# A change to a kernel

A Trainium2 kernel in raw Bass. Each change is traced through the code before it is run; then its result is given, and at the end why.

## The inputs

From the reference program:

~~~python
D_MODEL = 1024
BATCH = 1
SEQ = 512
DEPTH = 1
HEAD_DIM = 64
RWKV_HEADS = D_MODEL // HEAD_DIM
RWKV_WIDTH = RWKV_HEADS * HEAD_DIM
DECAY_LORA = 64
AAA_LORA = 64
GATE_LORA = 160
RWKV_COLS = 3 * RWKV_WIDTH + DECAY_LORA + AAA_LORA + GATE_LORA
GN_EPS = 64e-5
ATTN_PAIRS = ((128, 1), (512, 4), (2048, 16))
ATTN_GROUPS = 3
ATTN_HEADS_PER_GROUP = 4
ATTN_HEADS = ATTN_GROUPS * ATTN_HEADS_PER_GROUP
ATTN_WIDTH = ATTN_HEADS * HEAD_DIM
N_BRANCHES = 2
IN_COLS = RWKV_COLS + 3 * ATTN_WIDTH + N_BRANCHES * D_MODEL
D_FF = 2816
RMS_EPS = 1e-6
NEG_INF = -1e30
DEPTH_2 = 2
CTX_LEN = 256
GRID_W = 64
Q_BLOCK = 128
ROPE_THETA = 10000.0
EPS = 1e-6
MLA_HEADS = 6
MLA_Q_RANK = 256
MLA_KV_RANK = 128
MLA_NOPE = 64
MLA_ROPE = 32
MLA_V = 64
MLA_WIDTH = MLA_HEADS * MLA_V
GQA_HEADS = 6
GQA_KV_HEADS = 2
GQA_HEAD_DIM = 64
GQA_WIDTH = GQA_HEADS * GQA_HEAD_DIM
CONV_CH = 256
CONV_K = 31
MIX_WIDTH = MLA_WIDTH + GQA_WIDTH + CONV_CH
L_MLA_KV = 0
L_MLA_KR = L_MLA_KV + MLA_KV_RANK
def setup_inputs(seed=0):
    out = dict(first_inputs(seed))
    for name, value in second_inputs(seed + 1).items():
        if name != "x":
            out[name + "_2"] = value
    return out
def setup_inputs(seed=0):
    import zlib
    import numpy as np
    out = dict(_drawn_inputs(seed))
    spreads = {}
    factors = {'b_gate': 4.732,
     'rwkv_w2': 8.0,
     'rwkv_a0': 5.392,
     'rwkv_ln_b': 8.0,
     'attn_q_norm': 8.0,
     'attn_k_norm': 8.0,
     'ctx_2': 7.542,
     'c_ctx_2': 2.899,
     'norm_w_2': 8.0,
     'b_mod_2': 6.935,
     'mla_q_norm_2': 8.0,
     'mla_w_uq_2': 3.855,
     'mla_kv_norm_2': 8.0,
     'gqa_q_norm_2': 8.0,
     'gqa_k_norm_2': 8.0,
     'conv_dw_b_2': 8.0,
     'conv_ln_w_2': 8.0,
     'conv_ln_b_2': 8.0,
     'conv_pw_b_2': 8.0}
    for name, (base, spread) in spreads.items():
        noise = np.random.default_rng([zlib.crc32(name.encode()), seed]).standard_normal(out[name].shape)
        drawn = base * np.exp(spread * noise) if base else spread * noise
        out[name] = __import__('jax').numpy.asarray(drawn.astype(out[name].dtype))
    for name, factor in factors.items():
        out[name] = (out[name] * factor).astype(out[name].dtype)
    return out
~~~

## The kernel

This version passes the check below. Parts that the changes do not touch are left out, as marked.

~~~python
from contextlib import ExitStack
import itertools
import numpy as np
import concourse.bass as bass
from concourse import mybir
F32 = mybir.dt.float32
F32R = mybir.dt.float32r
I32 = mybir.dt.int32
ACT = mybir.ActivationFunctionType
ALU = mybir.AluOpType
AX = mybir.AxisListType.X
P = 128
D = 1024
T = 512
TC = 256
TT = T + TC
KT = D // P
# ... lines 18 to 24 left out
RW_HEADS = D // HD
PAIRS = RW_HEADS // 2
W_LORA, A_LORA, G_LORA = 64, 64, 160
RW_COLS = 3 * D + W_LORA + A_LORA + G_LORA
# ... lines 29 to 44 left out
KB = TT // P
MOD_TILES = 3 * D // P
# ... lines 47 to 49 left out
FFN_OUT_LOOPS = KT // 2
LORA_BLOCKS = 3
ROUND_ORDER = "SSSSS" + 12 * "M" + "S"
ATT_BLOCKS = 3 * (AT_TILES - 2)
MERGE_BLOCKS = 4 * KT
OUT_BLOCKS = KT
WIN2 = ["ca0", "cg0", "ca1", "cg1", "mq0", "mq1", "mkv", "kr", "gk", "gv", "gq0", "gq1", "gq2"]
# ... lines 57 to 63 stand in the diff
for step in SMALL2:
    SMALL2_AT[step] = PW0
    PW0 += 2 if step[0] == "q" else 1
SMALL2_BLOCKS = -(-PW0 // UNITS)
PW0 = SMALL2_BLOCKS * UNITS
V0 = PW0 + 4
def columns():
    out, at = {}, 0
# ... lines 72 to 85 left out
COL = columns()
def rope_tables(dim):
    r = dim // 2
    half = r // 2
    freqs = (np.float32(ROPE_THETA) ** (-np.arange(half, dtype=np.float32) / np.float32(half))).astype(np.float32)
    t = np.arange(T)
    cos, sin, partner = np.zeros((dim, T), np.float32), np.zeros((dim, T), np.float32), np.zeros(dim, int)
    for d in range(dim):
        pos = (t // GRID_W if d < r else t % GRID_W).astype(np.float32)
        ang = pos * freqs[d % half]
        first = d % r < half
        cos[d] = np.cos(ang)
        sin[d] = np.sin(ang) * (-1 if first else 1)
        partner[d] = d + half if first else d - half
# ... lines 100 to 108 left out
    before = (s < c).astype(np.float32)
    upto = (s <= c).astype(np.float32)
    after = (s > c).astype(np.float32)
# ... lines 112 to 153 left out
class Steps:
    def __init__(self, counter, names, times=1):
        self.sem, self.base, self.names, self.times, self.next = counter.sem, counter.total, list(names), times, 0
        self.index = {n: k for k, n in enumerate(self.names)}
        assert len(self.index) == len(self.names)
        counter.total += len(self.names) * times
    def at(self, name, i=0):
        return self.sem, self.base + self.index[name] + 1 + i * len(self.names)
    def before(self, name, i):
        assert self.base + self.index[name] + 1 > len(self.names), "a wait below one"
# ... lines 164 to 166 left out
    def inc(self, name):
        assert self.names[self.next % len(self.names)] == name, (self.names[self.next % len(self.names)], name)
        self.next += 1
        return self.sem, 1
class Stage:
    def __init__(self, k, blocks, pe=(), act=(), dve=(), times=1):
        self.k, self.b0, self.times = k, k.blocks, times
        self.entry = {"pe": (k.pe.sem, k.pe.total), "act": (k.act.sem, k.act.total), "dve": (k.dve.sem, k.dve.total)}
        self.pe, self.act, self.dve = Steps(k.pe, pe, times), Steps(k.act, act, times), Steps(k.dve, dve, times)
        k.blocks += blocks * times
    def enter(self, eng, mine):
        for name, (sem, count) in self.entry.items():
            if count:
                eng.wait_ge(sem, count)
        if mine != "pe" and self.b0:
            eng.wait_ge(self.k.blocks_used, self.b0)
def block_kernel(nc, xT, ctxT, vec, square, first, levels, trig, lora, wstream, outT):
    nblocks = wstream.shape[0]
    with ExitStack() as ctx:
# ... lines 186 to 196 left out
        const_in, first_in, levels_in, lora_in, vec_in, ctx_in, trig_in, sin_in, out_done = (
            sem(n) for n in ("const_in", "first_in", "levels_in", "lora_in", "vec_in", "ctx_in", "trig_in", "sin_in", "out_done"))
        tensor_ready, vector_ready = sem("tensor_ready"), sem("vector_ready")
        filled = sem("filled")
        at = [-(-nc.sbuf_base // 64) * 64]
# ... lines 202 to 209 left out
        VEC = fixed("VEC", [P, COL["total"]])
# ... lines 211 to 214 left out
        at[0] = max(at[0], shared_at + 4 * SC["total"])
        TRIG = nc.alloc_sbuf_tensor_at("TRIG", [P, SC["total"]], F32, offset=shared_at)
        EPS, TABLE = fixed("EPS", [P, 2]), fixed("TABLE", [P, 2])
# ... lines 218 to 221 left out
        CROOT = 2 * KB + 2
        ROOTN = fixed("ROOTN", [P, CROOT + 2 * (TC // P)])
        MX2, NM2, DEN2 = (fixed(n, [P, 4 * KB]) for n in ("MX2", "NM2", "DEN2"))
        at[0] = -(-at[0] // 64) * 64
        arena0 = at[0]
        arena = nc.sbuf_usable_end - arena0
        def place(name, shape, offset, dt=F32):
            size = int(np.prod(shape[1:])) * 4
            assert offset + size <= arena, (name, offset + size, arena)
            return nc.alloc_sbuf_tensor_at(name, shape, dt, offset=arena0 + offset)
        class Area:
            def __init__(self, at):
                self.at = at
            def __call__(self, name, shape, dt=F32):
                t = place(name, shape, self.at, dt)
# ... lines 237 to 239 left out
        bank = [psum[i // 2][:, i % 2, :] for i in range(8)]
        two_banks = [psum[i][:, :, :].rearrange("p a n -> p (a n)") for i in range(4)]
        col = lambda name, i=0, rows=slice(0, P): VEC[rows, bass.ds(COL[name] + i, 1)]
        eye, ones, heads = SQC[:, 0:P], SQC[:, P:2 * P], SQC[:, 2 * P:3 * P]
        HALVES = slice(0, UNITS // 2 * P), slice(UNITS // 2 * P, UNITS * P)
        def round_block(act, q, i=0, nb=0):
# ... lines 246 to 248 left out
            for z, half in enumerate(HALVES):
                if q == 0 and z == 1:
                    act.wait_ge(second_in, 16)
                act.activation(WHI[:, q % 2, half], RAW[:, q % 2, half], ACT.Copy).then_inc(rounded, 1)
        def tile_of(t, slot, u, m=P):
            return t[:, slot, u * P:u * P + m]
        def product(pe, out, slot, units, hi, lo, last, ready=None, second=None):
            mm = None
            for n, (u, kt) in enumerate(units):
# ... lines 258 to 274 left out
        class Norm:
            def __init__(self, hf, *groups):
                self.hf, self.groups = hf, groups
                self.blocks = [(g, b) for g, grp in enumerate(groups) for b in range(grp[1] // P)]
                self.order = [(g, t) for t in range(KT) for g in range(len(groups))]
                dve = ["first", "both", "rstd"] + [f"h{g}_{t}" for g, t in self.order[:2]]
                for k_, (g, t) in enumerate(self.order):
                    dve += [f"lo{g}_{t}"] + [f"h{g2}_{t2}" for g2, t2 in self.order[k_ + 2:k_ + 3]]
                self.st = Stage(k, 0, ("early", "sum", "spread"), ["std"] + [f"hi{g}_{t}" for g, t in self.order], dve)
        TOKENS = [(0, b) for b in range(BLOCKS)]
        CTX_TOKENS = [(0, b) for b in range(TC // P)]
        def token_sums(pe, blocks, out, src):
            for m, (g, b) in enumerate(blocks):
# ... lines 288 to 295 left out
        def both_sums(dve, st, w, early, late):
            dve.wait_ge(*st.pe.at("early"))
            dve.tensor_copy(ROOTN[:, 0:w], early[:, 0:w]).then_inc(*st.dve.inc("first"))
            dve.wait_ge(*st.pe.at("sum"))
            dve.wait_ge(*st.dve.at("first"))
            dve.tensor_tensor(ROOTN[:, 0:w], ROOTN[:, 0:w], late[:, 0:w], ALU.add).then_inc(*st.dve.inc("both"))
        def spread_roots(pe, blocks):
            for m, (g, b) in enumerate(blocks):
                mm = pe.matmul(bank[7 - g][:, b * P:(b + 1) * P], ROOTN[:, 2 * m:2 * m + 1].to_broadcast([P, P]), eye, start=True, stop=True)
            return mm
        def token_roots(act, blocks, sums):
            sums = ROOTN if sums is None else sums
            return act.activation(ROOTN[:, 0:2 * len(blocks)], sums[:, 0:2 * len(blocks)], ACT.Sqrt, scale=1.0 / D, bias=EPS[:, 0:1])
        def norm_scalar(act, nm, rounds={}):
# ... lines 310 to 313 left out
            for k_, (g, t) in enumerate(nm.order):
# ... lines 315 to 319 left out
                if shift:
                    ins = act.activation(hi(t), src, ACT.Identity, bias=shift(t))
# ... lines 322 to 324 left out
        def norm_vector(dve, nm, early, late):
# ... lines 326 to 330 left out
            dve.reciprocal(ROOTN[:, 0:w], ROOTN[:, 0:w]).then_inc(*st.dve.inc("rstd"))
# ... lines 332 to 341 left out
            for k_, (g, t) in enumerate(nm.order):
# ... lines 343 to 345 left out
                if shift:
                    ins = dve.scalar_tensor_tensor(out=lo(t), in0=src, scalar=shift(t), in1=high, op0=ALU.add, op1=ALU.subtract)
# ... lines 348 to 352 left out
        def context_sums(pe, out, src):
            return token_sums(pe, CTX_TOKENS, out, src)
        def context_spread(pe, out):
            for m in range(TC // P):
                mm = pe.matmul(out[:, m * P:(m + 1) * P], ROOTN[:, CROOT + 2 * m:CROOT + 2 * m + 1].to_broadcast([P, P]), eye, start=True, stop=True)
            return mm
        def context_hi(act, st, l, hf, ts):
            for t in ts:
                act.wait_ge(*st.dve.at(f"ch{t}"))
                act.activation(H2C[0][:, t, :], hf[:, t % 4, 0:TC], ACT.Identity, bias=MOD[:, l * MOD_TILES + t, 1:2]).then_inc(*st.act.inc(f"chi{t}"))
        def context_lo(dve, st, l, hf, spread):
            dve.wait_ge(*st.pe.at("cspread"))
            def scaled(t):
                if t >= 4:
                    dve.wait_ge(*st.dve.at(f"clo{t - 4}"))
                dve.scalar_tensor_tensor(out=hf[:, t % 4, 0:TC], in0=XC[:, t, :], scalar=MG[:, t, 1:2], in1=spread[:, 0:TC], op0=ALU.mult,
# ... lines 369 to 371 left out
            for t in range(KT):
                dve.wait_ge(*st.act.at(f"chi{t}"))
                dve.scalar_tensor_tensor(out=H2C[1][:, t, :], in0=hf[:, t % 4, 0:TC], scalar=MOD[:, l * MOD_TILES + t, 1:2], in1=H2C[0][:, t, :].bitcast(F32),
                                         op0=ALU.add, op1=ALU.subtract).then_inc(*st.dve.inc(f"clo{t}"))
# ... lines 376 to 379 left out
        def context_his():
            return [f"chi{t}" for t in range(KT)]
        def context_los():
            out = ["ch0", "ch1"]
            for t in range(KT):
                out += [f"clo{t}"] + [f"ch{t + 2}"] * (t + 2 < KT)
            return out
        class FFN:
            def __init__(self, norm_col, updates):
                self.gain, self.updates = norm_col, updates
# ... lines 390 to 395 stand in the diff
                self.squares = SQ_LATE if updates else SQ_FIRST
                self.zero = Stage(k, 0, (), (), ("zero",))
# ... lines 398 to 404 stand in the diff
        XC = place("XC", [P, KT, TC], xc_at)
        fa = Area(0)
        HHI, HLO = fa("HHI", [P, KT, T], F32R), fa("HLO", [P, KT, T], F32R)
        after_h = fa.at
        GHI, GLO = fa("GHI", [P, FT, T], F32R), fa("GLO", [P, FT, T], F32R)
        SILU = fa("SILU", [P, 2, T])
# ... lines 411 to 417 stand in the diff
        NHI, NLO = (place(n, [P, KT, T], (arena - 8 * KT * T) // 32 * 32 + m * 4 * KT * T, F32R) for m, n in enumerate(("NHI", "NLO")))
# ... lines 419 to 425 stand in the diff
        def gained_scalar(act, f, t):
            st = f.pre
            if f.updates:
                act.wait_ge(*st.dve.at(f"x{t}"))
            else:
                act.wait_ge(x_in[t], 16)
            act.activation(HHI[:, t, :], X[:, t, :], ACT.Copy, scale=col(f.gain, t)).then_inc(*st.act.inc(f"hi{t}"))
        def squared_scalar(act, f, t):
            st = f.pre
            if t >= 4:
                act.wait_ge(*st.dve.at(f"add{t - 4}"))
            act.activation(SQ4[:, t % 4, :], X[:, t, :], ACT.Square).then_inc(*st.act.inc(f"sq{t}"))
# ... lines 438 to 442 left out
        def added_vector(dve, f, t):
            st = f.pre
            dve.wait_ge(*st.act.at(f"sq{t}"))
            if t:
                dve.wait_ge(*st.dve.at(f"add{t - 1}"))
                dve.tensor_tensor(bank[6], bank[6], SQ4[:, t % 4, :], ALU.add).then_inc(*st.dve.inc(f"add{t}"))
            else:
                dve.tensor_copy(bank[6], SQ4[:, 0, :]).then_inc(*st.dve.inc("add0"))
        def ffn_tensor(pe, f):
# ... lines 452 to 465 left out
            for q in range(1, 4):
# ... lines 467 to 469 left out
                if q == 1:
                    if not f.updates:
# ... lines 472 to 482 left out
            def down(i):
                q = 0
                for n in range(2):
                    if not (f.updates and isinstance(i, int)):
                        pe.wait_ge(*st.dve.before(f"x{n}", i))
                    for m in range(FFN_OUT_PER_TILE):
                        units = [(u, UNITS * m + u) for u in range(UNITS) if UNITS * m + u < FT]
                        if m == FFN_OUT_PER_TILE - 1:
                            pe.wait_ge(*f.up.dve.last())
                        block_ready(pe, st.b0 + q, i, f.nb)
# ... lines 493 to 500 stand in the diff
                        q += 1
            if f.updates:
                down(0)
                with pe.Fori(1, FFN_OUT_LOOPS) as i:
                    down(i)
            else:
                with pe.Fori(0, FFN_OUT_LOOPS) as i:
                    down(i)
        def squares(act, st, parts, n, i, sqt):
            for c, (x, w) in enumerate(parts):
                if not (c and x is XC and "c0" not in st.dve.index):
# ... lines 512 to 514 left out
                act.activation(sqt[c][:, n, :], x[:, i * 2 + n, :], ACT.Square).then_inc(*st.act.inc(f"{'sc'[c]}q{n}"))
        def root_table(act):
            if root_table.loaded:
                act.wait_ge(tabled, root_table.loaded)
            act.activation(TABLE[:, :], EPS[:, 0:2], ACT.Sqrt).then_inc(tabled, 1)
# ... lines 520 to 526 left out
        def sum_squares(dve, st, parts, n, i, squares):
            for c in range(len(parts)):
# ... lines 529 to 533 left out
                dve.tensor_tensor(squares[1][c][:, :], squares[1][c][:, :], squares[0][c][:, 1 - n, :], ALU.add).then_inc(*st.dve.inc(f"{'ab'[c]}{n}"))
        def ffn_scalar(act, f):
# ... lines 536 to 546 left out
            block_out(act, st.b0)
            round_block(act, st.b0 + 2)
            act.wait_ge(*pre.dve.at(f"add{KT - 1}"))
            act.activation(SUMF[:, :], bank[6], ACT.Copy).then_inc(*pre.act.inc("copied"))
            act.activation(ROOTN[:, 2 * KB:CROOT], EPS[:, 0:2], ACT.Sqrt).then_inc(*pre.act.inc("table"))
            act.wait_ge(*pre.pe.at("sum"))
            token_roots(act, TOKENS, bank[5]).then_inc(*pre.act.inc("std"))
# ... lines 554 to 559 stand in the diff
                for n in range(2):
                    act.wait_ge(*st.dve.before(f"mul{n}", i))
                    unit(n, i)
# ... lines 563 to 576 stand in the diff
                context_hi(act, C, 0, HFC, range(KT // 2, KT))
            def step(i):
                for q in range(f.nb):
                    if not (f.updates and isinstance(i, int) and i == 0 and q < 3):
                        round_block(act, st.b0 + q + 2, i, f.nb)
                    if (q + 1) % (f.nb // 2) == 0:
                        n = q // (f.nb // 2)
                        if not f.updates:
                            act.wait_ge(*st.dve.at(f"x{n}", i))
                            act.activation(NHI[:, i * 2 + n, :], X[:, i * 2 + n, :], ACT.Copy, scale=VEC[:, bass.ds(i * 2 + (COL["mix_norm"] + n), 1)])\
# ... lines 587 to 590 left out
            if f.updates:
# ... lines 592 to 594 left out
                step(FFN_OUT_LOOPS - 1)
            else:
                for i in range(FFN_OUT_LOOPS):
                    step(i)
        def ffn_vector(dve, f):
            st, pre = f.up, f.pre
            w = 2 * BLOCKS
# ... lines 602 to 607 stand in the diff
                    block_out(dve, st.b0 + 2 * n, i, 4)
                    dve.tensor_tensor(gate, gate, FRSTD[:, :], ALU.mult).then_inc(*st.dve.inc(f"gate{n}"))
                    block_out(dve, st.b0 + 2 * n + 1, i, 4)
                    dve.tensor_tensor(up, up, FRSTD[:, :], ALU.mult).then_inc(*st.dve.inc(f"up{n}"))
                    dve.wait_ge(*st.act.at(f"silu{n}", i))
                    dve.wait_ge(*st.dve.at(f"up{n}", i))
                    dve.tensor_tensor(up, up, SILU[:, n, :], ALU.mult).then_inc(*st.dve.inc(f"mul{n}"))
                    dve.wait_ge(*st.act.at(f"hi{n}", i))
                    dve.tensor_tensor(GLO[:, i * 2 + n, :], up, GHI[:, i * 2 + n, :].bitcast(F32), ALU.subtract)\
                       .then_inc(*st.dve.inc(f"lo{n}"))
            st = f.down
            f.zero.enter(dve, "dve")
            no_squares(dve, len(f.parts), f.squares).then_inc(*f.zero.dve.inc("zero"))
            dve.wait_ge(*f.zero.dve.at("zero"))
            if f.updates:
# ... lines 623 to 633 stand in the diff
            with dve.Fori(0, FFN_OUT_LOOPS) as i:
                for n in range(2):
                    per = f.nb // 2
                    sum_squares(dve, st, f.parts, n, i, f.squares)
                    block_out(dve, st.b0 + per * (n + 1) - 1, i, f.nb)
                    xt = X[:, i * 2 + n, :]
                    dve.scalar_tensor_tensor(out=xt, in0=bank[4 + n], scalar=0.5, in1=xt, op0=ALU.mult, op1=ALU.add)\
                       .then_inc(*st.dve.inc(f"x{n}"))
                    if not f.updates:
# ... lines 643 to 652 left out
        class PairSet:
            def __init__(self, p, a):
# ... lines 655 to 671 left out
                over = lambda name, at, *shape: place(f"{name}{p}", [P, *shape], at)
# ... lines 673 to 679 left out
                self.BTOK, self.KTOK, self.VTOK = (over(n, e2_at + m * row, CHUNKS, HD) for m, n in enumerate(("BTOK", "KTOK", "VTOK")))
# ... lines 681 to 693 left out
        assert after_pairs <= arena, (after_pairs, arena)
        TWO = range(2)
        STREAMED, MODS, LOOP_BLOCKS = ROUND_ORDER.count("S"), ROUND_ORDER.count("M"), len(ROUND_ORDER)
        S_AT, M_AT = ([n for n, kind in enumerate(ROUND_ORDER) if kind == which] for which in "SM")
        PER_LAYER = MODS // LAYERS
# ... lines 699 to 719 left out
        for p in TWO:
            rw_dve += named(p, "dr", "r", "dv", "v", "csum", "cprev")
# ... lines 722 to 735 left out
        def paired_blocks(pe, b0, parts):
            block_ready(pe, b0)
            block_ready(pe, b0 + 1)
            for t in range(KT):
                for g, (norm, hi, lo, outs) in enumerate(parts):
# ... lines 741 to 745 left out
        def lora_tensor(pe, st):
            D, N = ffn1.down, mix.st
            n_hi, n_lo = (lambda t: NHI[:, t, :]), (lambda t: NLO[:, t, :])
            def gained(tiles):
                for t in tiles:
                    pe.wait_ge(*D.dve.at(f"nl{t % 2}", t // 2))
# ... lines 752 to 755 left out
            early_sums(pe, N, bank[3], D, SQ_FIRST)
            late_sums(pe, N, bank[2], D, SQ_FIRST)
# ... lines 758 to 786 left out
        def lora_vector(dve, st):
# ... lines 788 to 790 left out
            dve.tensor_scalar(KA1[:, :], VEC[:, COL["k_a"]:COL["k_a"] + KT], -1.0, 1.0, ALU.mult, ALU.add).then_inc(*V.inc("ka1"))
# ... lines 792 to 798 left out
            for c in range(LORA_BLOCKS):
# ... lines 800 to 802 left out
                dve.scalar_tensor_tensor(out=LD[:, c, :], in0=LDIF[:, c, :], scalar=col("mu_lora", c), in1=LP[:, c, 1:T + 1], op0=ALU.mult, op1=ALU.add)\
                   .then_inc(*V.inc(f"o{c}"))
        HALF = CHUNKS // 2
        def each_unit(pe, out, lhs, rhs):
            mm = None
            pe.sem_inc(tensor_ready)
            for n in range(CHUNKS):
                for h in range(2):
                    s = slice(h * HD, h * HD + HD)
                    mm = pe.matmul(out(s, n), lhs(s, n), rhs(s, n), start=True, stop=True)
            return mm
        def rwkv_tensor(pe, st):
# ... lines 815 to 822 left out
            with pe.Fori(0, PAIRS // 2) as i:
                def modulation(m):
                    half = m % 2
                    if half == 0:
# ... lines 827 to 831 left out
                    for u in range(KT // 2):
                        kt, cols = half * (KT // 2) + u, slice(u * ROW, (u + 1) * ROW)
# ... lines 834 to 941 left out
                def state_step(n, p):
# ... lines 943 to 946 left out
                    for h in range(2):
                        s = slice(h * HD, h * HD + HD)
                        pe.matmul(o(s), d.BTOK[s, n, :], d.ZS[s, n, HD:2 * HD], start=True, stop=False)
                        mm = pe.matmul(o(s), d.KTOK[s, n, :], d.VTOK[s, n, :], start=False, stop=n == 0)
                    if n:
                        pe.wait_ge(*V.at(f"s{n - 1}_{p}", i))
                        pe.sem_inc(tensor_ready)
                        for h in range(2):
                            s = slice(h * HD, h * HD + HD)
                            mm = pe.matmul(o(s), d.GT[s, n, :], d.SS[s, n, :], start=False, stop=True)
                    mm.then_inc(*S.inc(f"s{n}_{p}"))
                def result(p):
# ... lines 959 to 961 left out
                    for n in range(CHUNKS):
                        for h in range(2):
                            s = slice(h * HD, h * HD + HD)
# ... lines 965 to 1035 left out
        def rwkv_scalar(act, st):
# ... lines 1037 to 1039 left out
            with act.Fori(0, PAIRS // 2) as i:
# ... lines 1041 to 1068 left out
                for p in TWO:
                    d = SETS[p]
                    j = i * 2 + p
                    run("sg", p, d.SG[:, :], d.B[0], ACT.Sigmoid, S.at(f"zw_{p}", i), bias=col("w0", j))
                    run("aa", p, d.AA[:, :], d.B[1], ACT.Sigmoid, S.at(f"za_{p}", i), bias=col("a0", j))
                    run("gg", p, d.GG[:, :], d.B[2], ACT.Copy, S.at(f"g_{p}", i))
                act.dma_start(W3S[:, :, :], lora[:, bass.ds(i * 2 + 2, 2), :]).then_inc(lora_in, 16)
                for p in TWO:
                    d = SETS[p]
                    run("kksq", p, d.E1[:, :], d.RKV[:, 1, :], ACT.Square, V.at(f"k_{p}", i), scale=col("k_k", i * 2 + p))
                def decays(p):
                    d = SETS[p]
                    run("e1", p, d.E1[:, :], d.CSUM[:, :], ACT.Exp, V.at(f"csum_{p}", i), scale=-DECAY)
                    run("e2", p, d.E2[:, :], d.CSUM[:, :], ACT.Exp, scale=DECAY)
                def since_before(p):
                    d = SETS[p]
                    run("e3", p, d.E3[:, :], d.SG[:, :], ACT.Exp, V.at(f"cprev_{p}", i), scale=-DECAY)
# ... lines 1086 to 1092 left out
                for p in TWO:
                    d = SETS[p]
                    run("kkn", p, ROOT[:, p, :], d.B[0][:, 0:2 * BLOCKS], ACT.Sqrt, S.at(f"kkss_{p}", i))
# ... lines 1096 to 1098 left out
                for p in TWO:
                    d = SETS[p]
                    run("am1", p, d.RK[:, :], d.AA[:, :], ACT.Identity, A.at(f"aa_{p}", i), scale=col("k_a", i * 2 + p), bias=KA1[:, bass.ds(i * 2 + p, 1)])
# ... lines 1102 to 1131 left out
                for p in TWO:
                    run("dsq", p, SETS[p].DSQ[:, :], SETS[p].DV[:, :], ACT.Square, V.at(f"dd_{p}", i))
                for p in TWO:
                    run("sd", p, ROOT[:, p, :], SETS[p].B[0][:, 0:2 * BLOCKS], ACT.Sqrt, S.at(f"var_{p}", i), scale=1.0 / HD, bias=EPS[:, 1:2])
                raw(STREAMED - 1)
        def rwkv_vector(dve, st):
# ... lines 1138 to 1144 left out
            with dve.Fori(0, PAIRS // 2) as i:
# ... lines 1146 to 1161 left out
                def shift(c, p):
                    n, out, b = "rkv"[c], SETS[p].RKV[:, c, :], PBUF[p]
                    tt(f"d{n}_{p}", out, b[:, c, 0:T], b[:, c, 1:T + 1], ALU.subtract)
                    stt(f"{n}_{p}", out, out, col("mu_rkv", i * 6 + (p * 3 + c)), b[:, c, 1:T + 1], ALU.mult, ALU.add, V.at(f"d{n}_{p}", i))
# ... lines 1166 to 1206 left out
                for p in TWO:
# ... lines 1208 to 1211 left out
                    dve.tensor_tensor_scan(d.CSUM[:, :], FCC[:, FC["scan"]:FC["scan"] + T], d.SG[:, :], 0.0, ALU.mult, ALU.add)\
# ... lines 1213 to 1233 left out
                for p in TWO:
                    d = SETS[p]
                    tt(f"q_{p}", d.QS[:, :, :], n8(d.B[0]), n8(d.AR[:, 1, :]), ALU.add, S.at(f"q_{p}", i))
                    tt(f"gt_{p}", d.GT[:, :, :], n8(d.B[1]), ident, ALU.add, S.at(f"gt_{p}", i))
# ... lines 1238 to 1243 left out
                for p in TWO:
                    d = SETS[p]
                    stt(f"dd_{p}", d.DV[:, :], d.B[2], -1.0 / HD, d.OS[:, :], ALU.mult, ALU.add, S.at(f"mean_{p}", i))
                for p in TWO:
                    inverse(f"rinv_{p}", ROOT[:, p, :], A.at(f"sd_{p}", i))
                for p in TWO:
# ... lines 1250 to 1252 left out
                    ts(f"n1_{p}", dv, dv, col("ln_w", i * 2 + p), col("ln_b", i * 2 + p), ALU.mult, ALU.add, V.at(f"n0_{p}", i))
                    tt(f"n2_{p}", dv, dv, d.BON[:, :], ALU.add, V.at(f"n1_{p}", i))
# ... lines 1255 to 1257 left out
                for l in range(LAYERS):
                    ms = slice(l * PER_LAYER, (l + 1) * PER_LAYER)
                    bias = VEC[:, bass.ds(COL[f"b_mod{l}"] + i * PER_LAYER, PER_LAYER)].rearrange("p (n o) -> p n o", o=1).to_broadcast([P, PER_LAYER, 2])
                    ins = dve.tensor_tensor(MOD_SUM[:, ms, :], turned[:, ms, 0:2], bias, ALU.add)
                ins.then_inc(*V.inc("mod_sum"))
                dve.wait_ge(*V.at("mod_sum", i))
                for l in range(LAYERS):
                    ms = slice(l * PER_LAYER, (l + 1) * PER_LAYER)
                    ins = dve.tensor_tensor(MOD[:, bass.ds(l * MOD_TILES + i * PER_LAYER, PER_LAYER), :], turned[:, ms, 2:4], MOD_SUM[:, ms, :], ALU.add)
                ins.then_inc(*V.inc("mods"))
        YALO = place("YALO", [P, KT, T], after_h, F32R)
# ... lines 1269 to 1276 left out
        assert att_at.at <= pbuf_at, (att_at.at, pbuf_at)
        att_at.at = after_yh
        YBHI, YBLO = att_at("YBHI", [P, AT_TILES, T], F32R), att_at("YBLO", [P, AT_TILES, T], F32R)
        after_yb = att_at.at
        att_at.at = after_pairs
        SQA, VCH, RNA = (att_at(n, [P, 2, T]) for n in ("SQA", "VCH", "RNA"))
        att_at.at = after_pairs
# ... lines 1284 to 1288 left out
        P1, G1, P0, G0, MF = (place(n, [P, T], gated_at + 4 * T * i) for i, n in enumerate(("P1", "G1", "P0", "G0", "MF")))
        assert gated_at + 4 * 4 * T <= pbuf_at
        early_at = lambda n: PAE[:, n, :] if n < EARLY - 1 else DD[:, 2, :]
        att_at.at = pbuf_at
        UU2, DD2 = att_at("UU2", [P, 3, T]), att_at("DD2", [P, 3, T])
        assert att_at.at <= after_pairs
# ... lines 1295 to 1350 left out
        def attention_in_scalar(act, st):
# ... lines 1352 to 1355 left out
            def square(m):
                if m >= 2:
                    act.wait_ge(*S.at(f"sum{normed(m - 2)}"))
                act.activation(SQA[:, m % 2, :], projected(*NORM_ORDER[m]), ACT.Square).then_inc(*A.inc(f"sq{normed(m)}"))
            def deviation(m):
# ... lines 1361 to 1363 left out
                act.activation(RNA[:, m % 2, :], bank[4 + m % 2], ACT.Sqrt, scale=1.0 / HD, bias=EPS[:, 0:1])\
# ... lines 1365 to 1386 left out
        def attention_in_vector(dve, st):
            A, V, S = st.act, st.dve, st.pe
            st.enter(dve, "dve")
            for m, (c, s) in enumerate(NORM_ORDER):
# ... lines 1391 to 1416 left out
        assert NU == 2 * EARLY
# ... lines 1418 to 1433 left out
        def attention_tensor(pe, st):
# ... lines 1435 to 1442 left out
            def scores(u):
                c, g, h = UNITS_AT[u]
                hs = slice(h * HD, h * HD + HD)
# ... lines 1446 to 1451 left out
            for u, (c, g, h) in enumerate(UNITS_AT):
                hs = slice(h * HD, h * HD + HD)
# ... lines 1454 to 1479 left out
        def attention_scalar(act, st):
            A, V, S = st.act, st.dve, st.pe
            st.enter(act, "act")
            def weights(hp):
                mm = PARTS[hp][1]
                act.wait_ge(*V.at(f"sub{hp}"))
                act.activation(mm, mm, ACT.Exp, scale=HD ** -0.5).then_inc(*A.inc(f"e{hp}"))
# ... lines 1487 to 1494 left out
            def filler_out(b):
                block_out(act, st.b0 + b)
                if b % 2 == 0:
                    n = b // 2 if b < 2 * EARLY else MERGE_ORDER[0]
                    act.wait_ge(*V.at(f"pa{b // 2 - 1}")) if b else None
                    act.activation(G0[:, :], bank[6 if b == 0 else 7 if b < 2 * EARLY else 0], ACT.Sigmoid, bias=col("b_gate", n)).then_inc(*A.inc(f"ga{n}"))
            filler_round(0)
            filler_out(0)
            for u, (c, g, h) in enumerate(UNITS_AT):
                hs = slice(h * HD, h * HD + HD)
# ... lines 1505 to 1507 left out
                for b in range(BLOCKS):
                    cols = slice((2 * b + (2 - width(g) if b else 1)) * P, (2 * b + 2) * P)
                    ins = act.activation(PEX[:, cols], two_banks[u % 2][:, cols], ACT.Exp, scale=HD ** -0.5, bias=NM[:, u, b:b + 1],
# ... lines 1511 to 1538 left out
        def attention_vector(dve, st):
# ... lines 1540 to 1544 left out
            def den_out(u):
                c, g, h = UNITS_AT[u]
                hs = slice(h * HD, h * HD + HD)
                dve.wait_ge(*S.at(f"db{u}"))
                dve.tensor_copy(in_order(PARTS[c % 2][2][hs, g, :], g), ordered(two_banks[2][hs, 0:T], g)).then_inc(*V.inc(f"d{u}"))
            def combine(hp, part):
# ... lines 1551 to 1561 left out
                elif part == 1:
# ... lines 1563 to 1565 left out
                    tt("s0", RS[:, 0, :], dd[:, 0, :], dd[:, 1, :], ALU.add)
                    after("s0")
                    tt("s1", RS[:, 1, :], RS[:, 0, :], dd[:, 2, :], ALU.add)
# ... lines 1569 to 1581 left out
            for u, (c, g, h) in enumerate(UNITS_AT):
                sc = two_banks[u % 2]
                dve.wait_ge(*S.at(f"sc{u}"))
                if g == 0:
                    dve.tensor_tensor(sc[:, P:2 * P], sc[:, P:2 * P], mask(1, 1), ALU.add)
                    dve.tensor_tensor(four(sc)[:, 1:, :], four(sc)[:, 1:, :], mask(0, 2).rearrange("p (o n) -> p o n", o=1)
                                      .to_broadcast([P, BLOCKS - 1, 2 * P]), ALU.add).then_inc(*V.inc(f"mk{u}"))
                else:
                    dve.tensor_tensor(four(sc)[:, :, P:], four(sc)[:, :, P:], mask(g, 1).rearrange("p (o n) -> p o n", o=1)
                                      .to_broadcast([P, BLOCKS, P]), ALU.add).then_inc(*V.inc(f"mk{u}"))
# ... lines 1592 to 1613 left out
        assert ma.at == gated_at
        SIN = place("SIN", [P, T], xc_at - 4 * T)
        assert max(gated_at + 5 * 4 * T, upper) <= xc_at - 4 * T
# ... lines 1617 to 1621 left out
        for b, (q, n) in enumerate(merge_blocks()):
# ... lines 1623 to 1626 left out
        def merge_tensor(pe, st):
            A, V = st.act, st.dve
            before = {6: att.act.at(f"u{NU - 1}"), 7: att.dve.at(f"pa{EARLY - 1}")}
            for b, (q, n) in enumerate(merge_blocks()):
# ... lines 1631 to 1639 left out
        def merge_scalar(act, st):
            A, V = st.act, st.dve
            before = {"ga": "pa7"}
            for b, (q, n) in enumerate(merge_blocks()):
# ... lines 1644 to 1647 left out
                if b and q[0] == "g":
# ... lines 1649 to 1652 left out
                    act.activation(G0[:, :] if q == "ga" else second_gate(n), bank[merge_bank(q, n)], ACT.Sigmoid,
                                   bias=col("b_gate", n + (KT if q == "gb" else 0))).then_inc(*A.inc(f"{q}{n}"))
# ... lines 1655 to 1658 left out
            act.dma_start(XC[:, :, :], ctxT).then_inc(ctx_in, 16)
            act.dma_start(TRIG[:, :], trig[:, 0:SC["total"]]).then_inc(trig_in, 16)
            act.dma_start(SIN[:, :], trig[:, SC["total"]:]).then_inc(sin_in, 16)
        def merge_vector(dve, st):
            A, V = st.act, st.dve
            st.enter(dve, "dve")
            for b, (q, n) in enumerate(merge_blocks()):
# ... lines 1666 to 1675 left out
                dve.tensor_tensor(MF[:, :], early_at(n) if n < EARLY else P0[:, :], P1[:, :], ALU.add).then_inc(*V.inc(f"sum{n}"))
# ... lines 1677 to 1696 left out
        def out_vector(dve, f):
            st = f.pre
            st.enter(dve, "dve")
            for t in range(KT):
                block_out(dve, st.b0 + t)
                dve.tensor_tensor(X[:, t, :], bank[4 + t % 2], X[:, t, :], ALU.add).then_inc(*st.dve.inc(f"x{t}"))
                gained_vector(dve, f, t)
                added_vector(dve, f, t)
        class Layer:
            def __init__(self, l):
                self.l, self.last = l, l == LAYERS - 1
                self.width = T if self.last else TT
                self.parts = [(0, T)] if self.last else [(0, T), (T, TC)]
# ... lines 1710 to 1815 left out
        sa.at = after_h2c
# ... lines 1817 to 1860 left out
        def win_tensor(pe, L, before):
            st, C, N = L.win, L.context, L.norm.st
# ... lines 1863 to 1868 left out
            if not L.last:
                pe.wait_ge(*C.dve.at(f"clo{KT - 1}"))
# ... lines 1871 to 1878 left out
            if L.last:
# ... lines 1880 to 1882 left out
                context_sums(pe, bank[4][:, 2 * KB:], [SQ_LATE[0][1][:, 1, :]]).then_inc(*S.inc("csum"))
# ... lines 1884 to 1889 left out
            if L.last:
                pe.wait_ge(*V.at("crstd"))
                context_spread(pe, bank[5]).then_inc(*S.inc("cspread"))
            for t in range(FRONT2):
                if t >= 2:
# ... lines 1895 to 1899 left out
                    for at, n, out in L.parts_of(t):
                        if at:
                            pe.wait_ge(*C.dve.at(f"clo{KT - 1}"))
# ... lines 1903 to 1935 left out
                if t == VAR_AFTER:
                    pe.wait_ge(*A.at("csq"))
                    conv_sum(pe, L, SQ2, 6, False).then_inc(*S.inc("var"))
        RW_LAST = {0: "cg0", 1: "cg0", 2: "cg1", 3: "cg1", 4: "lo mq", 5: "lo mq", 6: "lo mkv", 7: "kr ctx", 8: "rope gk"}
        def win_scalar(act, L):
# ... lines 1941 to 1944 left out
            if L.last:
                act.wait_ge(*V.at("cboth"))
                act.activation(ROOTN[:, CROOT:], ROOTN[:, CROOT:], ACT.Sqrt, scale=1.0 / D, bias=EPS[:, 0:1]).then_inc(*A.inc("cstd"))
            for t in range(FRONT2):
# ... lines 1949 to 1997 left out
                if t == MEAN_AFTER:
# ... lines 1999 to 2001 left out
                    ins.then_inc(*A.inc("csq"))
# ... lines 2003 to 2007 left out
        def win_vector(dve, L):
# ... lines 2009 to 2016 left out
            if L.last:
                w = 2 * (TC // P)
                dve.wait_ge(*S.at("csum"))
                dve.tensor_copy(ROOTN[:, CROOT:], bank[4][:, 0:w]).then_inc(*V.inc("cfirst"))
                dve.wait_ge(*V.at("cfirst"))
                dve.tensor_tensor(ROOTN[:, CROOT:], ROOTN[:, CROOT:], bank[4][:, 2 * KB:2 * KB + w], ALU.add).then_inc(*V.inc("cboth"))
                dve.wait_ge(*A.at("cstd"))
                dve.reciprocal(ROOTN[:, CROOT:], ROOTN[:, CROOT:]).then_inc(*V.inc("crstd"))
# ... lines 2025 to 2041 left out
            for t in range(FRONT2):
                tile = WIN2[t] if t < len(WIN2) else None
                for s in L.win_plan().get(t, ()):
# ... lines 2045 to 2067 left out
                    else:
# ... lines 2069 to 2075 left out
                        dve.tensor_tensor(dst, dst, rn[:, 0:T], ALU.add).then_inc(*V.inc(f"rope {name}"))
                if tile == "kr":
# ... lines 2078 to 2083 left out
                    dve.tensor_tensor(KR[up, 0:T], KR[up, 0:T], RW[up, t % 4, 0:T], ALU.add).then_inc(*V.inc("kr rope"))
# ... lines 2085 to 2149 left out
        def small_scalar(act, L):
# ... lines 2151 to 2163 left out
            for i in range(2):
                for at, n, place_at in cp:
                    ins = act.activation(RW[:, i, at:at + n], CACC[:, i, place_at:place_at + n], ACT.Silu,
                                         scale=col(f"cln_w{l}", i), bias=col(f"cln_b{l}", i))
# ... lines 2168 to 2338 left out
        def heads_vector(dve, L):
# ... lines 2340 to 2356 left out
            def inverse(j):
                c, h = 2 * j % COLS, COLS + 2 * j % COLS
                dve.wait_ge(*A.at(f"exh{2 * j + 1}"))
                if us[2 * j][3] < BLOCKS:
                    dve.tensor_tensor(DEN2[:, c:c + 2], DEN2[:, c:c + 2], DEN2[:, h:h + 2], ALU.add).then_inc(*V.inc(f"dn{j}"))
# ... lines 2362 to 2434 left out
        def out2_vector(dve, L):
            st = L.out
            st.enter(dve, "dve")
            with dve.Fori(0, KT // 2) as i:
                for n in range(2):
                    sum_squares(dve, st, L.sources, n, i, SQ_LATE)
                    block_out(dve, st.b0 + n, i, 2)
                    for c, (at, w) in enumerate(L.parts):
                        x = (XC if c else X)[:, i * 2 + n, :]
                        dve.scalar_tensor_tensor(out=x, in0=bank[4 + n + 2 * c][:, 0:w],
                                                 scalar=MOD[:, i * 2 + (L.l * MOD_TILES + 2 * KT + n), c:c + 1], in1=x,
                                                 op0=ALU.mult, op1=ALU.add).then_inc(*st.dve.inc(f"{'xc'[c]}{n}"))
# ... lines 2447 to 2459 left out
        def final_vector(dve, st):
# ... lines 2461 to 2463 left out
            dve.reciprocal(ROOTN[:, 0:2 * BLOCKS], ROOTN[:, 0:2 * BLOCKS]).then_inc(*st.dve.inc("rstd"))
# ... lines 2465 to 2485 left out
        def _(sp):
            sp.dma_start(VEC[:, :], vec).then_inc(vec_in, 16)
            sp.dma_start(X[:, 0, :], xT[:, 0, :]).then_inc(x_in[0], 16)
            for half, landed in zip(HALVES, (raw_full[0], second_in)):
                sp.dma_start(RAW[:, 0, half], wstream[0][:, half]).then_inc(landed, 16)
# ... lines 2491 to 2506 left out
        def _(pool):
            pool.memset(EPS[:, 0:1], RMS_EPS).then_inc(filled, 1)
            pool.memset(EPS[:, 1:2], GN_EPS).then_inc(filled, 1)
            for s in range(2):
                for z, half in enumerate(HALVES):
                    pool.wait_ge(rounded, 2 * s + z + 1)
                    pool.tensor_tensor(WLO[:, s, half], RAW[:, s, half], WHI[:, s, half].bitcast(F32), ALU.subtract).then_inc(split, 1)
            with pool.Fori(1, nblocks // 2) as i:
                for s in range(2):
                    for z, half in enumerate(HALVES):
                        pool.wait_ge(rounded, i * 4 + (2 * s + z + 1))
                        pool.tensor_tensor(WLO[:, s, half], RAW[:, s, half], WHI[:, s, half].bitcast(F32), ALU.subtract).then_inc(split, 1)
# ... lines 2519 to 2537 left out
        def _(act):
# ... lines 2539 to 2561 left out
            act.wait_ge(ctx_in, 16)
# ... lines 2563 to 2570 left out
        def _(dve):
# ... lines 2572 to 2589 left out
            dve.wait_ge(ctx_in, 16)
# ... lines 2591 to 2751 left out
~~~

## The check

Each version is built for the chip and then run in the instruction-level simulator with its race detector on. The run must end, and the outputs must be finite and agree with the reference within bounds. A version can fail by a data race, a semaphore race, a deadlock, NaN or inf, wrong values, a read of memory that it has not written, or a refusal by the build. The simulator fills memory that was never written with NaN and refuses most reads of bytes that still belong to an earlier tile. The race detector takes semaphore waits and drains, with what follows from them, as order. Queue order serves between TensorE's matmuls and transposes, except in the row-tile case below; on another engine it does not order a compute instruction's write after an earlier compute instruction's read, whatever the distance. It also counts as data races, when nothing orders them, two engines on one PSUM bank and 32-partition quadrant, reads included; two matmuls from different row tiles of one tiling mode into one bank and quadrant; and two Pool instructions in which different Q7 cores both read or both write the same 16 partitions, the cores being counted from each operand's start partition. A wait on an engine's compute instruction covers its earlier compute instructions. Most reads of SBUF or PSUM bytes last written under another tensor's name are refused, padding included.

## Change 1, to the kernel above

~~~diff
--- before.py
+++ after.py
@@ -57,7 +57,7 @@
 GATE2_BLOCKS = Y_TILES
 FRONT2 = len(WIN2) + GATE2_BLOCKS
 TAPS_AFTER = {2: (0, 7), 3: (0, 8), 4: (0, 8), 5: (0, 8), 13: (1, 6), 14: (1, 6), 15: (1, 6), 16: (1, 6), 17: (1, 7)}
-MEAN_AFTER, VAR_AFTER = 18, 19
+MEAN_AFTER, VAR_AFTER = 19, 20
 CONTEXT_AFTER = {1: range(0, KT // 2), 2: range(KT // 2, KT)}
 SMALL2 = [(kind, int(h)) for kind, h in (s.split() for s in "q 0,kn 0,q 1,kn 1,q 2,q 3,kn 2,q 4,q 5".split(","))]
 SMALL2_AT, PW0 = {}, 0
@@ -390,6 +390,8 @@
                 names = lambda *kinds: [f"{n}{t}" for t in range(KT) for n in kinds]
                 self.pre = Stage(k, KT if updates else 0, ("sum", "spread"), (names("hi", "sq") if updates else names("hi") + names("sq")) + ["copied", "table", "std", "rstd"],
                                  (names("x", "lo", "add") if updates else names("lo") + names("add")) + ["root"])
+                if updates:
+                    self.squared = Stage(k, 0, (), ("csq0", "csq1"), ("ca0", "ca1", "ca2"))
                 self.up = Stage(k, 4, (), ("silu0", "hi0", "silu1", "hi1"), ("gate0", "up0", "mul0", "lo0", "gate1", "up1", "mul1", "lo1"), FT // 2)
                 self.nb = 2 * FFN_OUT_PER_TILE
                 self.parts = [(X, T)]
@@ -398,7 +400,7 @@
                 nexts = () if updates else ("nh",)
                 if updates:
                     self.mod_gain = Stage(k, 0, (), (), ("gain",))
-                    self.context = Stage(k, 0, ("csum", "cspread"), ["csq0", "csq1", "cstd"] + context_his(), ["ca0", "ca1", "ca2", "crstd"] + context_los())
+                    self.context = Stage(k, 0, ("csum", "cspread"), ["cstd"] + context_his(), ["crstd"] + context_los())
                 self.down = Stage(k, self.nb, (), [f"{n}{z}" for z in range(2) for n in nexts + ("sq", "cq")[:len(self.parts)]],
                                   [f"{n}{z}" for z in range(2) for n in ("a", "b")[:len(self.parts)] + ("x",) + ("nl",) * (not updates)], FFN_OUT_LOOPS)
         xc_at = (arena - 4 * KT * TC) // 64 * 64
@@ -411,7 +413,8 @@
         SUMF, FRSTD = fa("SUMF", [P, T]), fa("FRSTD", [P, T])
         upper = fa.at
         SQ_LATE = ([fa("SQX", [P, 2, T]), fa("SQCTX", [P, 2, TC])], [fa("SUMX", [P, T]), fa("SUMCTX", [P, TC])])
-        assert fa.at <= xc_at
+        sums_end = fa.at
+        assert sums_end + 4 * KT * TC <= xc_at
         fb = Area(0)
         SQ_FIRST = ([fb("SQX1", [P, 2, T])], [fb("SUMX1", [P, T])])
         assert fb.at <= after_h
@@ -419,7 +422,8 @@
         ca = Area(0)
         H2C = [ca(n, [P, KT, TC], F32R) for n in ("H2CHI", "H2CLO")]
         after_h2c = ca.at
-        CSQ, HFC = ca("CSQ", [P, KT, TC]), ca("HFC", [P, 4, TC])
+        HFC = ca("HFC", [P, 4, TC])
+        CSQ = place("CSQ", [P, KT, TC], sums_end)
         assert ca.at <= after_h
         na = Area(after_h)
         SQ4, HF = na("SQ4", [P, 4, T]), na("HF", [P, 4, T])
@@ -493,8 +497,8 @@
                         product(pe, bank[4 + n], (st.b0 + q) % 2, units, lambda t: GHI[:, t, :], lambda t: GLO[:, t, :],
                                 (m == 0, m == FFN_OUT_PER_TILE - 1)).then_inc(k.blocks_used, 1)
                         if f.updates and isinstance(i, int) and q == 0:
-                            pe.wait_ge(*f.context.dve.at("ca2"))
-                            context_sums(pe, bank[3], [CSQ[:, 0, :]]).then_inc(*f.context.pe.inc("csum"))
+                            pe.wait_ge(*f.squared.dve.at("ca2"))
+                            context_sums(pe, bank[7], [CSQ[:, 0, :]]).then_inc(*f.context.pe.inc("csum"))
                         if f.updates and isinstance(i, int) and q == 1:
                             pe.wait_ge(*f.context.dve.at("crstd"))
                             context_spread(pe, bank[6]).then_inc(*f.context.pe.inc("cspread"))
@@ -554,6 +558,11 @@
             round_block(act, st.b0 + 3)
             act.wait_ge(*pre.pe.at("spread"))
             act.activation(FRSTD[:, :], bank[7], ACT.Copy).then_inc(*pre.act.inc("rstd"))
+            if f.updates:
+                act.wait_ge(ctx_in, 16)
+                for z in range(2):
+                    half = slice(z * KT // 2, (z + 1) * KT // 2)
+                    act.activation(CSQ[:, half, :], XC[:, half, :], ACT.Square).then_inc(*f.squared.act.inc(f"csq{z}"))
             unit(0, 0, head=True)
             unit(1, 0)
             with act.Fori(1, FT // 2) as i:
@@ -563,14 +572,10 @@
             st = f.down
             if f.updates:
                 C = f.context
-                act.wait_ge(ctx_in, 16)
                 C.enter(act, "act")
-                for z in range(2):
-                    half = slice(z * KT // 2, (z + 1) * KT // 2)
-                    act.activation(CSQ[:, half, :], XC[:, half, :], ACT.Square).then_inc(*C.act.inc(f"csq{z}"))
                 round_block(act, st.b0 + 2)
                 act.wait_ge(*C.pe.at("csum"))
-                act.activation(ROOTN[:, CROOT:], bank[3][:, 0:2 * (TC // P)], ACT.Sqrt, scale=1.0 / D, bias=EPS[:, 0:1]).then_inc(*C.act.inc("cstd"))
+                act.activation(ROOTN[:, CROOT:], bank[7][:, 0:2 * (TC // P)], ACT.Sqrt, scale=1.0 / D, bias=EPS[:, 0:1]).then_inc(*C.act.inc("cstd"))
                 round_block(act, st.b0 + 3)
                 context_hi(act, C, 0, HFC, range(KT // 2))
                 round_block(act, st.b0 + 4)
@@ -602,6 +607,13 @@
             dve.wait_ge(*pre.act.at("std"))
             dve.reciprocal(ROOTN[:, 0:w], ROOTN[:, 0:w]).then_inc(*pre.dve.inc("root"))
             dve.wait_ge(*pre.act.at("rstd"))
+            if f.updates:
+                C = f.squared
+                dve.wait_ge(*C.act.at("csq1"))
+                for z, n in enumerate((KT // 2, KT // 4, KT // 8)):
+                    if z:
+                        dve.wait_ge(*C.dve.at(f"ca{z - 1}"))
+                    dve.tensor_tensor(CSQ[:, 0:n, :], CSQ[:, 0:n, :], CSQ[:, n:2 * n, :], ALU.add).then_inc(*C.dve.inc(f"ca{z}"))
             with dve.Fori(0, FT // 2) as i:
                 for n in range(2):
                     gate, up = bank[2 * n], bank[2 * n + 1]
@@ -623,11 +635,6 @@
                 C = f.context
                 gain_vector(dve, 0, f.mod_gain)
                 C.enter(dve, "dve")
-                dve.wait_ge(*C.act.at("csq1"))
-                for z, n in enumerate((KT // 2, KT // 4, KT // 8)):
-                    if z:
-                        dve.wait_ge(*C.dve.at(f"ca{z - 1}"))
-                    dve.tensor_tensor(CSQ[:, 0:n, :], CSQ[:, 0:n, :], CSQ[:, n:2 * n, :], ALU.add).then_inc(*C.dve.inc(f"ca{z}"))
                 dve.wait_ge(*C.act.at("cstd"))
                 dve.reciprocal(ROOTN[:, CROOT:], ROOTN[:, CROOT:]).then_inc(*C.dve.inc("crstd"))
                 context_lo(dve, C, 0, HFC, bank[6])
~~~

### Trace

1. The hunks, in the diff's order.
 - `MEAN_AFTER, VAR_AFTER` go from 18, 19 to 19, 20.
 - A `squared` stage (act csq0, csq1; dve ca0 to ca2) is added between `pre` and `up` when `updates` is set.
 - `context` loses those five names.
 - `CSQ` moves from after `H2C` to `sums_end`, with an assert; `HFC` takes the old place.
 - The `csum` matmul waits on `f.squared` and writes bank 7 instead of bank 3.
 - ACT squares `XC` after `rstd` and before `unit(0, 0)`. The old squares and their `ctx_in` wait go, and `cstd` reads bank 7.
 - DVE folds `CSQ` before the up loop, and the old fold goes.

2. MEAN and VAR. `FRONT2 = len(WIN2) + GATE2_BLOCKS` is 13 + `Y_TILES`. With MIX_WIDTH = 384 + 384 + 256 = 1024, `Y_TILES` is presumably 8, so t runs 0 to 20. Does `if t == VAR_AFTER` still fire? Yes, at t = 20, the last trip. The last taps are at t = 17, still before the mean at 19. The chain runs mean at 19, `csq` at 19, and PE at 20 waits `A.at("csq")`, as before with one step between. The name lists and the bank of the mean are left out. The printed lines show no cycle.

3. Counter order. `Steps.inc` asserts the sequence within its own stage, while counts follow creation order. ACT issues pre.rstd, csq0, csq1, then the `up` units, matching pre, squared, up. DVE issues root, ca0, ca1, ca2, then gate0. Later come zero, gain, then crstd and the los. Names and increments match on both engines.

4. Could the three extra DVE counts disturb `before` waits? With base B after root, `up` now starts at B+3. For i = 1, `before` equals `at` of trip 0, which is correct in any base. For i = 0, `before("up1", 0)` would be B+3+6-8 = B+1, which is ca0. The printed ACT code uses `before("mul{n}", i)` only in `Fori(1, ...)`. PE's head lines are partly left out. Even a wait on ca0 there would hang only if PE met it before issuing `spread`, and no printed line shows such a wait. In `down`, trip 0 takes no such wait under `updates`, and the Fori starts at 1.

5. Is there a cycle through the new head? ACT's squares need pre.pe `spread` and `ctx_in`. ACT issued the context DMA in `merge_scalar`, before the FFN. ACT has already rounded blocks b0+2 and b0+3 before it waits for `spread`, as before. The DVE fold waits csq1, and its gate product comes next. csq1 itself waits for nothing that comes from ACT's `unit(0, 0, head=True)`. No ring appears.

6. Accesses to `XC`. The DMA is ordered by `act.wait_ge(ctx_in, 16)` directly before the squares. Later XC updates are in the out2 stage, far after. The operand is fp32 SBUF in and out on ACT, which is legal. DVE's fold is SBUF fp32: n = 4 writes tiles 0:4 from 4:8, n = 2 writes 0:2 from 2:4, n = 1 writes tile 0. Every pair is disjoint, and each waits the preceding `ca`. csq1's wait also covers csq0.

7. Bytes of `CSQ`. HHI and HLO take 32768; GHI and GLO, at FT = 22, take 90112; SILU 4096; SUMF and FRSTD 4096. `upper` is 131072. SQX 4096, SQCTX 2048, SUMX 2048 and SUMCTX 1024 give `sums_end` = 140288. CSQ ends at 148480. Nothing of the up or down phase lies there. Earlier tenants were read by PE, ACT or DVE before `pre` finished: ACT has waited `add7` and `spread`, and ACT's own reads are earlier than increments those waits rest on. `NHI` and `NLO` may share bytes, but their readers ended long before.

8. `SIN` stands at xc_at - 2048, loaded in `merge_scalar`, and the new assert only guards xc_at. Can CSQ reach SIN? Since xc_at = arena - 8192 (rounded), overlap needs arena below about 158720. Taking UNITS = 8, the fixed tensors include RAW, WHI and WLO (24576), X (16384), SQC (1536), and smaller tables plus the shared TRIG area. From about 208 KiB usable, as the Trainium skill's SBUF page gives, the fixed tensors would have to pass about 54272. The named large ones give 42496; VEC, TRIG and the left-out tensors are unknown. The total cannot be formed, and the place where SIN is consumed is also left out. This stays a residual risk, and no printed line shows a clash.

9. `HFC` now sits at 16384 to 20480, over HLO. Its first write is in `context_lo`, after `C.enter(dve, "dve")`, which waits `blocks_used` to the end of `up` because context is created after `up`. PE's HLO reads are over. H2C gets the same cover: `C.enter(act, "act")` still stands ahead of `context_hi`. Closed by the block wait.

10. Bank 7. ACT copies it into FRSTD (`rstd`), then squares; DVE folds after csq1; PE waits `ca2` before `csum`. The write therefore follows the read. Up products use banks 0 to 3, down uses 4 and 5, and cspread uses 6. ACT reads bank 7 after `C.pe.at("csum")`. PSUM collisions, per the Trainium skill's PSUM page, go by bank and quadrant; no second engine touches bank 7 here. Leaving bank 3 removes a user, and DVE's last read of bank 3 gains no new party.

11. Lifetime of CSQ after the fold: PE reads tile 0 in down(0), `csum` follows, and ACT's `cstd` and DVE's `crstd` chain onto it. Later layer buffers on these bytes come after those stages. `ROOTN[:, CROOT:]` is written by the same instruction as before; pre uses columns below CROOT.

12. Weighing. No printed access is unordered, and the counters agree. The riskiest new access is the ACT write of CSQ at `sums_end`, closed against earlier tenants by `pre.pe.at("spread")` and `add7`, with SIN's distance unproven. The forecast is a pass, with doubt from SIN and the hidden convolution schedule.

Verdict before the run: it passes the check (chance of passing: 77 in 100).

### Result

The version passed the check. It also gave the right result on a Trainium2 chip.

## Why change 1 passed

A near version failed with a data race:

~~~text
PsumBankConflict: PSUM bank conflict (core 0): PE WRITE(psum1) and the earlier DVE WRITE(psum1) both use PSUM bank 3, partitions 0-31, and nothing orders them: the earlier instruction is DVE instruction #845 and engine PE is only synchronized with DVE instructions through #841.
Prior Instruction I-14284 : DVE TensorTensor wait:S[vector_steps]>=R[DVE_tmp_14281] out=[dt.float32@psum1_set+512:[[1024, 128], [1, 512]]] in=[dt.float32@psum1_set+512:[[1024, 128], [1, 512]], dt.float32@SILU_73_set+512:[[1024, 128], [1, 512]]] op=AluOpType.mult  update:S[vector_steps]++1
[cut]
~~~

From that version to this one:

~~~diff
--- before.py
+++ after.py
@@ -499,5 +499,5 @@
                         if f.updates and isinstance(i, int) and q == 0:
                             pe.wait_ge(*f.squared.dve.at("ca2"))
-                            context_sums(pe, bank[3], [CSQ[:, 0, :]]).then_inc(*f.context.pe.inc("csum"))
+                            context_sums(pe, bank[7], [CSQ[:, 0, :]]).then_inc(*f.context.pe.inc("csum"))
                         if f.updates and isinstance(i, int) and q == 1:
                             pe.wait_ge(*f.context.dve.at("crstd"))
@@ -576,5 +576,5 @@
                 round_block(act, st.b0 + 2)
                 act.wait_ge(*C.pe.at("csum"))
-                act.activation(ROOTN[:, CROOT:], bank[3][:, 0:2 * (TC // P)], ACT.Sqrt, scale=1.0 / D, bias=EPS[:, 0:1]).then_inc(*C.act.inc("cstd"))
+                act.activation(ROOTN[:, CROOT:], bank[7][:, 0:2 * (TC // P)], ACT.Sqrt, scale=1.0 / D, bias=EPS[:, 0:1]).then_inc(*C.act.inc("cstd"))
                 round_block(act, st.b0 + 3)
                 context_hi(act, C, 0, HFC, range(KT // 2))
~~~

The fold `ca0` to `ca2` now runs before the up loop, so `pe.wait_ge(*f.squared.dve.at("ca2"))` no longer covers the DVE work of that loop. In the kernel before the change, `ca2` stood in `context`, after every `mul1`, and the same wait protected bank 3. At q = 0 nothing else printed does, since `f.up.dve.last()` is awaited only at `m == FFN_OUT_PER_TILE - 1`.

The near version kept `context_sums(pe, bank[3], ...)`. Its message names a DVE mult on `psum1+512` with `SILU+512`. That is `up = bank[3]` times `SILU[:, 1, :]`, the `mul1` line, against a PE write (likely the `csum` matmul). PE was synchronized only through DVE #841, and the instruction is #845.

Bank 7 holds because its previous user is ACT's `act.activation(FRSTD[:, :], bank[7], ACT.Copy)`. ACT then issues `csq1`, DVE awaits `rstd` and `csq1` before the fold, and PE awaits `ca2`. The copy is thus finished before `csum` writes. ACT reads the sums only after `C.pe.at("csum")`. The rule, that two engines on one bank and quadrant need an order, is in the check and the Trainium skill's PSUM page.

The trace in hindsight. The forecast was right. Step 10 decided it: it followed `rstd`, `csq1`, `ca2` and `csum` on bank 7. Its words "no second engine touches bank 7 here" are false: PE writes it and ACT reads it twice, for `rstd` and `cstd`, all ordered. "Leaving bank 3 removes a user" misses the reason: with `ca2` hoisted, the wait no longer covers `mul1`. The byte totals 131072, 140288 and 148480 recount correctly. Step 2 guessed `Y_TILES`; steps 4 and 8 rested on left-out lines. The pass settles their doubts for this build: no hang from the head waits, no failing clash with `SIN`, and a working convolution schedule at 19 and 20.

To carry over. When a producer is hoisted ahead of a loop, check what else the consumer's wait on it used to cover, above all another engine's last use of the PSUM bank that the consumer writes.
